# A change to a kernel

A Trainium2 kernel in Tile for eight cores. Each change is traced through the code before it is run; then its result is given, and at the end why.

## The inputs

From the reference program:

~~~python
D_MODEL = 1024
BATCH = 1
SEQ = 2048
DEPTH = 1
DEC_BATCH = 1
DEC_SEQ = 512
PAST_LEN = 128
N_MIXERS = 4
D_FF = 4 * D_MODEL
EPS = 1e-6
POOL_WINDOWS = (2, 4, 8, 16)
N_POOL_GROUPS = len(POOL_WINDOWS)
POOL_GROUP = D_MODEL // N_POOL_GROUPS
CONV_WIDTH = 31
SGU_WIDTH = D_MODEL
SGU_HEADS = 4
SGU_HEAD_DIM = SGU_WIDTH // SGU_HEADS
SGU_CHUNK = 128
FNET_GROUPS = 4
FNET_GROUP = D_MODEL // FNET_GROUPS
N_POOL_LAYERS = (DEPTH - 0 + N_MIXERS - 1) // N_MIXERS
N_CONV_LAYERS = (DEPTH - 1 + N_MIXERS - 1) // N_MIXERS
N_SGU_LAYERS = (DEPTH - 2 + N_MIXERS - 1) // N_MIXERS
N_FNET_LAYERS = (DEPTH - 3 + N_MIXERS - 1) // N_MIXERS
kernel_name = "interleaved_pool_conv_sgu_fourier_encoder"
_drawn_inputs = setup_float32
def setup_float32(seed: int = 0) -> dict:
    key = jax.random.key(0)
    ks = jax.random.split(key, 32)
    D = D_MODEL
    def nrm(k, shape, scale):
        return jax.random.normal(k, shape, jnp.float32) * scale
    def gain(k, shape):
        return 1.0 + 0.05 * jax.random.normal(k, shape, jnp.float32)
    return {
        "x_prompt": nrm(ks[0], (BATCH, SEQ, D), 1.0),
        "x_sample": nrm(ks[1], (DEC_BATCH, DEC_SEQ, D), 1.0),
        "norm_mix_g": gain(ks[2], (DEPTH, D)),
        "norm_mlp_g": gain(ks[3], (DEPTH, D)),
        "w_up": nrm(ks[4], (DEPTH, D, D_FF), D ** -0.5),
        "w_down": nrm(ks[5], (DEPTH, D_FF, D), D_FF ** -0.5),
        "final_norm_g": gain(ks[6], (D,)),
        "pool_w": nrm(ks[7], (N_POOL_LAYERS, N_POOL_GROUPS, POOL_GROUP, POOL_GROUP), POOL_GROUP ** -0.5),
        "pool_scale": gain(ks[8], (N_POOL_LAYERS, D)),
        "conv_w_in": nrm(ks[9], (N_CONV_LAYERS, D, 2 * D), D ** -0.5),
        "conv_b_in": nrm(ks[10], (N_CONV_LAYERS, 2 * D), 0.02),
        "conv_dw": nrm(ks[11], (N_CONV_LAYERS, CONV_WIDTH, D), CONV_WIDTH ** -0.5),
        "conv_dw_b": nrm(ks[12], (N_CONV_LAYERS, D), 0.02),
        "conv_ln_g": gain(ks[13], (N_CONV_LAYERS, D)),
        "conv_ln_b": nrm(ks[14], (N_CONV_LAYERS, D), 0.02),
        "conv_w_out": nrm(ks[15], (N_CONV_LAYERS, D, D), D ** -0.5),
        "conv_b_out": nrm(ks[16], (N_CONV_LAYERS, D), 0.02),
        "sgu_w_in": nrm(ks[17], (N_SGU_LAYERS, D, 2 * SGU_WIDTH), D ** -0.5),
        "sgu_b_in": nrm(ks[18], (N_SGU_LAYERS, 2 * SGU_WIDTH), 0.02),
        "sgu_ln_g": gain(ks[19], (N_SGU_LAYERS, SGU_WIDTH)),
        "sgu_ln_b": nrm(ks[20], (N_SGU_LAYERS, SGU_WIDTH), 0.02),
        "sgu_ws": nrm(ks[21], (N_SGU_LAYERS, SGU_HEADS, SGU_CHUNK, SGU_CHUNK), SGU_CHUNK ** -0.5),
        "sgu_bs": gain(ks[22], (N_SGU_LAYERS, SGU_HEADS, SGU_CHUNK)),
        "sgu_w_out": nrm(ks[23], (N_SGU_LAYERS, SGU_WIDTH, D), SGU_WIDTH ** -0.5),
        "sgu_b_out": nrm(ks[24], (N_SGU_LAYERS, D), 0.02),
        "fnet_w_out": nrm(ks[25], (N_FNET_LAYERS, D, D), D ** -0.5),
        "fnet_b_out": nrm(ks[26], (N_FNET_LAYERS, D), 0.02),
    }
def setup_float32(seed=0):
    import zlib
    import numpy as np
    out = dict(_drawn_inputs(seed))
    spreads = {}
    factors = {}
    for name, (base, spread) in spreads.items():
        noise = np.random.default_rng([zlib.crc32(name.encode()), seed]).standard_normal(out[name].shape)
        drawn = base * np.exp(spread * noise) if base else spread * noise
        out[name] = __import__('jax').numpy.asarray(drawn.astype(out[name].dtype))
    for name, factor in factors.items():
        out[name] = (out[name] * factor).astype(out[name].dtype)
    return out
def setup_inputs():
    return {k: jnp.asarray(v).astype(jnp.bfloat16) for k, v in setup_float32(0).items()}
~~~

## The kernel

This version passes the check below.

~~~python
from contextlib import ExitStack
import ml_dtypes
import numpy as np
import concourse.bass as bass
from concourse import mybir
from concourse.libnrt import PhysicalAddress, get_dma_mask_from_physical, physical_to_logical_core_id
D = 1024
F = 4096
S_P = 2048
S_S = 512
NP_ = 256
NS_ = 64
NT = NP_ + NS_
WINS = (2, 4, 8, 16)
EPS = 1e-6
KT = D // 128
FT = F // 128
DS = D // 2 + 1
ROWS = (128, 128, 112)
REACH = (((0, 136, 0),), ((120, 256, 0),), ((0, 8, 0), (248, 320, 8)))
WID = (136, 136, 80)
PITCH = (144, 144, 80)
BOFF = (0, 4 * PITCH[0], 4 * (PITCH[0] + PITCH[1]))
NBAND = 4 * sum(PITCH)
TOEP = 144
NSTAT = 4 * TOEP
NEND = 4 * WID[2] + NS_
def input_shard_spec():
    return {}
def _rank0_of(arm):
    first = arm.logical - arm.logical % 8
    for k in range(128):
        if physical_to_logical_core_id(k, arm.node_id_4) == first:
            return PhysicalAddress.from_phys(k, node_id=arm.node_id_4)
    raise AssertionError(first)
def _inside(g, t, lo, hi, win):
    a, b = np.maximum(t - win // 2, lo), np.minimum(t + win // 2, hi)
    return (g >= a) & (g < b), b - a
def _table():
    r, t = np.arange(128)[:, None], np.arange(TOEP)[None] - 8
    stat = [_inside(r, t, -999, 999, win)[0] / win - (r == t) for win in WINS]
    ends = np.zeros((8, ROWS[2], NEND), np.float32)
    for pid in range(8):
        own = 256 * pid
        rows_s = min(max(64 * pid - 8, 0), S_S - 80) + np.arange(80)[:, None]
        rows_p = np.concatenate([max(own - 8, 0) + np.arange(16), min(own + 248, S_P - 16) + np.arange(16)])[:, None]
        cols_s = 64 * pid + np.arange(64)[None]
        cols_p = own + np.concatenate([np.arange(8), 248 + np.arange(8)])[None]
        mine = (rows_p >= own) & (rows_p < own + 256)
        for w, win in enumerate(WINS):
            o = w * WID[2]
            full, cnt = _inside(rows_s, cols_s, 0, S_S, win)
            ends[pid, :80, o + 16:o + 80] = full / cnt - (rows_s == cols_s)
            full, cnt = _inside(rows_p, cols_p, 0, S_P, win)
            ends[pid, 80:, o:o + 16] = full / cnt - mine * _inside(rows_p, cols_p, -9999, 9999, win)[0] / win
        ends[pid, :80, 4 * WID[2]:] = rows_s == cols_s
    return np.concatenate(stat, 1).astype(ml_dtypes.bfloat16), ends.astype(ml_dtypes.bfloat16)
def kernel(tc, ins, outs):
    nc = tc.nc
    bf, f32 = mybir.dt.bfloat16, mybir.dt.float32
    AF, OP = mybir.ActivationFunctionType, mybir.AluOpType
    ENG = mybir.EngineType
    ts = bass.ts
    stat_np, ends_np = _table()
    stat_t = nc.inline_tensor(stat_np, name="band_table")
    ends_t = nc.inline_tensor(ends_np, name="ends_table")
    x_p, x_s = ins["x_prompt"][0], ins["x_sample"][0]
    w_up = ins["w_up"][0].rearrange("(k p) f -> p k f", p=128)
    w_dn = ins["w_down"][0].rearrange("(k p) d -> p k d", p=128)
    pool_w = ins["pool_w"][0].rearrange("g (c p) e -> p (g c) e", p=128)
    out_p, out_s = outs[0][0], outs[1][0]
    with ExitStack() as st:
        E = st.enter_context
        c = E(tc.sbuf_pool(name="c", bufs=1))
        wup_pool = E(tc.sbuf_pool(name="wup", bufs=5))
        wk = E(tc.sbuf_pool(name="wk", bufs=3))
        ps = E(tc.psum_pool(name="ps", bufs=8))
        pro = tc.sbuf_pool(name="pro", bufs=1)
        pr = pro.__enter__()
        def bank():
            return ps.tile([128, 512], f32, name="mm")
        pw = pr.tile([128, 8, 256], bf, name="pw")
        gv = pr.tile([24, 128], bf, name="gv")
        scb = pr.tile([128, D], bf, name="scb")
        xt = [pr.tile([128, D], bf, name=f"xt{r}") for r in range(3)]
        stat = c.tile([128, NSTAT], bf, name="stat")
        ends = pr.tile([ROWS[2], NEND], bf, name="ends")
        ident = c.tile([128, 128], bf, name="ident")
        nc.gpsimd.memset(ident[:], 0.0)
        nc.gpsimd.affine_select(out=ident[:], in_=ident[:], compare_op=OP.not_equal, fill=1.0, base=0, pattern=[[-1, 128]], channel_multiplier=1)
        ident = ident[:]
        for i, n in enumerate(("norm_mix_g", "norm_mlp_g")):
            nc.gpsimd.dma_start(out=gv[8 * i:8 * i + 8], in_=ins[n][0].rearrange("(k p) -> k p", p=128))
        nc.gpsimd.dma_start(out=gv[16:24], in_=ins["final_norm_g"].rearrange("(k p) -> k p", p=128))
        for arm in tc.SwitchCoreId([ENG.SP]):
            rank = arm.logical % 8
            own, s0 = 256 * rank, min(max(64 * rank - 8, 0), S_S - 80)
            before, after = max(own - 8, 0), min(own + 248, S_P - 16)
            nc.sync.dma_start(out=xt[0][:], in_=x_p[own:own + 128, :])
            nc.sync.dma_start(out=xt[1][:], in_=x_p[own + 128:own + 256, :])
            nc.sync.dma_start(out=xt[2][0:80], in_=x_s[s0:s0 + 80, :])
            nc.sync.dma_start(out=xt[2][80:96], in_=x_p[before:before + 16, :])
            nc.sync.dma_start(out=xt[2][96:112], in_=x_p[after:after + 16, :])
            nc.sync.dma_start(out=scb[0:32, 0:512], in_=ins["pool_scale"][0:1, 0:512].to_broadcast([32, 512]))
            nc.sync.dma_start(out=stat[:], in_=stat_t[:, :])
            nc.sync.dma_start(out=ends[:], in_=ends_t[rank])
        nc.sync.dma_start(out=pw[:, 0:4], in_=pool_w[:, 0:4])
        nc.sync.dma_start(out=scb[:, 512:D], in_=ins["pool_scale"][0:1, 512:D].to_broadcast([128, 512]))
        nc.sync.dma_start(out=pw[:, 4:8], in_=pool_w[:, 4:8])
        wub = []
        wdn = c.tile([128, FT, D], bf, name="wdn")
        def load_up(b):
            t = wup_pool.tile([128, KT, 512], bf, name="wub")
            for h in range(2 if b < 3 else 1):
                ks = slice(4 * h, 4 * h + 4) if b < 3 else slice(0, KT)
                nc.sync.dma_start(out=t[:, ks], in_=w_up[:, ks, ts(b, 512)])
            wub.append(t)
        for b in range(FT // 4):
            load_up(b)
        for h in range(2):
            for b in range(4):
                nc.sync.dma_start(out=wdn[:, ts(b, 8), ts(h, 512)], in_=w_dn[:, ts(b, 8), ts(h, 512)])
        g3b = c.tile([128, D], bf, name="g3b")
        nc.sync.dma_start(out=g3b[:], in_=ins["final_norm_g"].rearrange("(o d) -> o d", o=1).to_broadcast([128, D]))
        warm = c.tile([128, 512], bf, name="warm")
        nc.vector.memset(warm[:], 1.0)
        ones = warm[:, 0:128]
        epst = c.tile([128, 1], f32, name="epst")
        nc.vector.memset(epst[:], EPS)
        ssq = pr.tile([128, 6], f32, name="ssq")
        nc.vector.memset(ssq[:], 1.0)
        rest = pr.tile([128, 3], f32, name="rest")
        rms = pr.tile([128, 4], f32, name="rms")
        nc.scalar.activation(out=rms[:, 3:4], in_=epst[:], func=AF.Sqrt)
        gcol = c.tile([128, 24], f32, name="gcol")
        pws = pr.tile([128, 8, 256], bf, name="pws")
        diag = c.tile([128, KT, 128], bf, name="diag")
        junk = pr.tile([128, D], bf, name="junk")
        junk2 = [pr.tile([128, 640], bf, name=f"junk2_{r}") for r in range(3)]
        s1 = pr.tile([128, 3], f32, name="s1")
        band = pr.tile([128, NBAND], bf, name="band")
        dT = pr.tile([128, KT, NT], bf, name="dT")
        sq2 = pr.tile([128, KT, NT], bf, name="sq2")
        pad = [c.tile([128, 128], bf, name=f"pad{i}") for i in range(4)]
        x2g = c.tile([128, KT, NT], bf, name="x2g")
        x2r = c.tile([128, KT, NT], bf, name="x2r")
        a2T = c.tile([128, FT, NT], bf, name="a2T")
        xtok = [c.tile([128, KT, 128], bf, name=f"xtok{i}") for i in range(2)]
        s2b = c.tile([128, NT], f32, name="s2b")
        rms2 = c.tile([128, NT], f32, name="rms2")
        def dve_square(r, part, a, b):
            nc.vector.scalar_tensor_tensor(out=junk2[r][0:ROWS[r], 0:b - a], in0=xt[r][0:ROWS[r], a:b], scalar=1.0,
                                           in1=xt[r][0:ROWS[r], a:b], op0=OP.mult, op1=OP.mult,
                                           accum_out=ssq[0:ROWS[r], part:part + 1])
        def act_square(r, part, a, b):
            nc.scalar.activation(out=junk[0:ROWS[r], a:b], in_=xt[r][0:ROWS[r], a:b], func=AF.Square,
                                 accum_out=ssq[0:ROWS[r], part:part + 1])
        def invert(r):
            nc.vector.reciprocal(s1[0:ROWS[r], r:r + 1], rms[0:ROWS[r], r:r + 1])
        def scale_band(r, w0, w1):
            n = ROWS[r]
            to = band[0:n, BOFF[r] + w0 * PITCH[r]:BOFF[r] + w1 * PITCH[r]]
            if r < 2:
                to = to.rearrange("p (w c) -> p w c", w=w1 - w0)[:, :, 0:WID[r]]
                fr = stat[:, w0 * TOEP:w1 * TOEP].rearrange("p (w c) -> p w c", w=w1 - w0)[:, :, 8 - 8 * r:8 - 8 * r + WID[r]]
            else:
                fr = ends[:, w0 * WID[2]:w1 * WID[2]]
            nc.vector.tensor_scalar(out=to, in0=fr, scalar1=s1[0:n, r:r + 1], scalar2=None, op0=OP.mult)
        with tc.manual_schedule(engines={ENG.PE, ENG.DVE, ENG.Activation, ENG.Pool}):
            wp = bank()
            def spin(n):
                for i in range(n):
                    nc.tensor.matmul(wp[:], lhsT=ones, rhs=warm[:], start=True, stop=True)
            for p in range(32, 128, 32):
                nc.gpsimd.tensor_copy(scb[p:p + 32, 0:512], scb[0:32, 0:512])
            def scale_pool(eng, a, n, half=None):
                cols = slice(0, 256) if half is None else ts(half, 128)
                eng.tensor_tensor(
                    out=pws[:, a:a + n, cols].rearrange("p (g c) e -> p g c e", c=2),
                    in0=pw[:, a:a + n, cols].rearrange("p (g c) e -> p g c e", c=2),
                    in1=scb[:, 128 * a:128 * (a + n)].rearrange("p (g c e) -> p g c e", g=n // 2, c=1)[:, :, :, cols].to_broadcast([128, n // 2, 2, 256 if half is None else 128]),
                    op=OP.mult)
            px, pd = {}, {}
            def place(e, homes=None, rs=(0, 1, 2)):
                if e not in px:
                    px[e] = [(0, NT, home[e] if e < 2 else bank(), 0)] if homes is None else [(0, 192, homes[0], 320), (192, NT, homes[1], 320)]
                for r in rs:
                    a, b = ((0, 128), (128, 256), (256, 320))[r]
                    for lo, hi, t, at in px[e]:
                        l, h = max(lo, a), min(hi, b)
                        if l >= h:
                            continue
                        rhs = ident[:, l - a:h - a] if r < 2 else ends[0:80, 4 * WID[2]:]
                        n = ROWS[r] if r < 2 else 80
                        nc.tensor.matmul(t[:, at + l - lo:at + h - lo], lhsT=xt[r][0:n, ts(e, 128)], rhs=rhs,
                                         start=(l == lo and e != 4), stop=False, skip_group_check=True)
            pd[5] = wp
            for k in range(2, 5):
                pd[k] = bank()
            home = [bank(), bank()]
            early = ((0, None), (1, None), (2, (pd[2], pd[3])), (3, (pd[4], pd[5])), (4, home))
            pd[0], pd[1] = bank(), bank()
            spin(6)
            for r in range(2):
                if r:
                    spin(1)
                for e, homes in early:
                    place(e, homes, (r,))
            def root(r):
                n = ROWS[r]
                nc.scalar.activation(out=rms[0:n, r:r + 1], in_=ssq[0:n, 2 * r:2 * r + 1], func=AF.Sqrt, scale=1.0 / D, bias=rest[0:n, r:r + 1])
            def share(r):
                n = ROWS[r]
                nc.vector.tensor_scalar(out=rest[0:n, r:r + 1], in0=ssq[0:n, 2 * r + 1:2 * r + 2], scalar1=1.0 / D, scalar2=EPS, op0=OP.mult, op1=OP.add)
            act_square(0, 0, 0, 512)
            dve_square(0, 1, 512, D)
            share(0)
            act_square(1, 2, 0, 448)
            dve_square(1, 3, 448, D)
            root(0)
            act_square(2, 4, 0, 608)
            dve_square(2, 5, 608, D)
            share(1)
            share(2)
            gps = pd[0][:, NT:NT + 24]
            nc.tensor.matmul(gps, lhsT=gv[:], rhs=ident[0:24, 0:24], start=True, stop=True, skip_group_check=True)
            for e, homes in early:
                place(e, homes, (2,))
            root(1)
            root(2)
            nc.scalar.activation(out=gcol[:], in_=gps, func=AF.Copy)
            invert(0)
            scale_band(0, 0, 4)
            invert(1)
            invert(2)
            scale_band(1, 0, 1)
            scale_band(2, 0, 4)
            scale_band(1, 1, 4)
            scale_pool(nc.vector, 0, 2, 0)
            scale_pool(nc.gpsimd, 0, 2, 1)
            for h in range(2):
                scale_pool(nc.gpsimd, 2, 2, h)
            for g in range(2, 4):
                scale_pool(nc.gpsimd, 2 * g, 2)
            def pooled(k, r):
                for i, (a, b, o) in enumerate(REACH[r]):
                    o += BOFF[r] + (k // 2) * PITCH[r]
                    nc.tensor.matmul(pd[k][:, a:b], lhsT=xt[r][0:ROWS[r], ts(k, 128)], rhs=band[0:ROWS[r], o:o + b - a],
                                     start=(r == 0 and k not in (2, 3, 4, 5)), stop=(r == 2 and i == 1), skip_group_check=True)
            def drain_pooled(k):
                if k % 2:
                    nc.scalar.activation(out=dT[:, k], in_=pd[k][:, 0:NT], func=AF.Copy, scale=gcol[:, k:k + 1])
                else:
                    nc.vector.tensor_scalar(out=dT[:, k], in0=pd[k][:, 0:NT], scalar1=gcol[:, k:k + 1], scalar2=None, op0=OP.mult)
            def fold(b, a):
                nc.vector.tensor_tensor(out=sq2[:, a], in0=sq2[:, a], in1=sq2[:, b], op=OP.add)
            def mix(e):
                g = e // 2
                for cc in range(2):
                    for lo, hi, t, at in px[e]:
                        nc.tensor.matmul(t[:, at:at + hi - lo], lhsT=pws[:, 2 * g + cc, ts(e % 2, 128)], rhs=dT[:, 2 * g + cc, lo:hi],
                                         start=False, stop=(cc == 1), skip_group_check=True)
            def settle(e):
                for lo, hi, t, at in px[e]:
                    nc.scalar.activation(out=x2r[:, e, lo:hi], in_=t[:, at:at + hi - lo], func=AF.Copy)
                nc.vector.tensor_scalar(out=x2g[:, e], in0=x2r[:, e], scalar1=gcol[:, 8 + e:9 + e], scalar2=None, op0=OP.mult)
                if e % 2 or e == 6:
                    nc.vector.tensor_tensor(out=sq2[:, e], in0=x2r[:, e], in1=x2r[:, e], op=OP.mult)
                else:
                    nc.gpsimd.tensor_tensor(out=sq2[:, e], in0=x2r[:, e], in1=x2r[:, e], op=OP.mult)
            for k in range(6):
                pooled(k, 0)
            for ks in ((0, 1), (2, 3, 4, 5)):
                for r in (1, 2):
                    for k in ks:
                        pooled(k, r)
                        if r == 2:
                            drain_pooled(k)
            zz = []
            def up_k(ft, k):
                b = wub[ft // 4]
                nc.tensor.matmul(zz[ft][:, 0:NT], lhsT=b[:, k, ts(ft % 4, 128)], rhs=x2g[:, k], start=(k == 0), stop=(k == KT - 1))
            def more_pooled(k):
                pd[k] = bank()
                for r in range(3):
                    pooled(k, r)
                drain_pooled(k)
            mix(0)
            mix(1)
            more_pooled(6)
            settle(0)
            settle(1)
            mix(2)
            settle(2)
            more_pooled(7)
            mix(3)
            settle(3)
            zz.append(bank())
            zz.append(bank())
            for k in range(KT):
                for ft in range(2):
                    up_k(ft, k)
                for e in {1: (4,), 2: (5,), 3: (6, 7)}.get(k, ()):
                    if e > 4:
                        place(e)
                    mix(e)
                    settle(e)
            for j in range(4, KT):
                nc.gpsimd.tensor_scalar(out=diag[:, j], in0=ident, scalar1=gcol[:, 16 + j:17 + j], scalar2=None, op0=OP.mult)
            for t in pad:
                nc.gpsimd.memset(t[:], 0.0)
            def up_evac(ft):
                t = wk.tile([128, NT], bf, name="relu")
                nc.vector.scalar_tensor_tensor(out=t[:], in0=zz[ft][:, 0:NT], scalar=0.0, in1=s2b[:], op0=OP.max, op1=OP.mult)
                nc.scalar.activation(out=a2T[:, ft], in_=t[:], func=AF.Square)
            def up(ft):
                zz.append(bank())
                for k in range(KT):
                    up_k(ft, k)
            fold(7, 6)
            fold(5, 4)
            fold(6, 4)
            fold(3, 2)
            fold(1, 0)
            fold(2, 0)
            fold(4, 0)
            up(2)
            up(3)
            q = bank()
            nc.tensor.matmul(q[:, 0:NT], lhsT=ones, rhs=sq2[:, 0], start=True, stop=True)
            nc.scalar.activation(out=rms2[:], in_=q[:, 0:NT], func=AF.Sqrt, scale=1.0 / D, bias=epst[:])
            nc.vector.reciprocal(s2b[:], rms2[:])
            for ft in range(4):
                up_evac(ft)
            blocks = [(ci, bd, bt) for ci in range(2) for bd in range(4) for bt in range(4)]
            for ft in range(4, FT):
                up(ft)
                up_evac(ft)
                for ci, bd, bt in blocks[32 * (ft - 4) // (FT - 4):32 * (ft - 3) // (FT - 4)]:
                    t0 = 128 * ci + 32 * bt
                    nc.vector.transpose(out=xtok[ci][32 * bt:32 * bt + 32, :, 32 * bd:32 * bd + 32],
                                        in_=x2r[32 * bd:32 * bd + 32, :, t0:t0 + 32])
            pro.__exit__(None, None, None)
            rvp = E(tc.sbuf_pool(name="rvp", bufs=1, reuse_waits="tile"))
            near = [rvp.tile([128, 3, D], bf, name=f"near{i}") for i in range(2)]
            far = [rvp.tile([128, 4, D], bf, name=f"far{i}") for i in range(2)]
            near.append(rvp.tile([128, 2, DS], f32, name="near2"))
            far.append(rvp.tile([128, 2, DS], f32, name="far2"))
            os_near = rvp.tile([128, 2, D], bf, name="os_near")
            os_far = rvp.tile([128, 2, D], bf, name="os_far")
            ysend = rvp.tile([64, DS], f32, name="ysend")
            ysend_y = ysend[:].bitcast(bf)
            nc.gpsimd.memset(near[2][:], 0.0)
            nc.gpsimd.memset(far[2][:], 0.0)
            shared = [t[:] for t in near + far]
            cc = E(tc.collective(replica_groups=[list(range(8))], shared_outs=shared, sems=7))
            GROUPS = (((1, 2, 3, 4, 5, 6, 7),), ((1, 2), (3, 4, 5), (6, 7)), ((1, 2), (3, 4, 5), (6, 7)))
            FIRST = (0, 1, 4)
            def slot(ci, r):
                if ci < 2:
                    return near[ci][:, r - 1] if r < 4 else far[ci][:, r - 4]
                if r < 4:
                    return near[2][64:128, 0] if r == 3 else near[2][64 * (r - 1):64 * r, 1]
                return far[2][64 * (r % 2):64 * (r % 2) + 64, (r - 4) // 2]
            def send(ci, src, a, b, first=False, last=False):
                for arm in tc.SwitchCoreId([ENG.Pool]):
                    rank = arm.logical % 8
                    if rank == 0:
                        if first:
                            cc.wait_entry_barrier(synchronizes=shared)
                        if last:
                            for g, ranks in enumerate(GROUPS[ci]):
                                cc.wait_inc(cc.sems[FIRST[ci] + g], (3 if ci == 2 else 1) * sum(16 if r < 4 else 8 for r in ranks),
                                            acquire=[near[0][:], far[0][:]] if ci == 0 else [slot(ci, r) for r in ranks])
                        continue
                    to = _rank0_of(arm)
                    dst = slot(ci, rank)[:, a:b]
                    sem = cc.sems[FIRST[ci] + [g for g, ranks in enumerate(GROUPS[ci]) if rank in ranks][0]]
                    cc.remote_dma(dst, src[:, a:b], remote_sem=sem, pid=to.pnc, routing_id=to.rid,
                                  dma_engine_mask=get_dma_mask_from_physical(arm.pa.phys, to.phys))
            def store(*pairs):
                for arm in tc.SwitchCoreId([ENG.SP]):
                    if arm.logical % 8 == 0:
                        for to, fr in pairs:
                            nc.sync.dma_start(out=to, in_=fr)
            def gather(ci, yo):
                send(ci, yo, 0, D, first=(ci == 0), last=True)
                dst = out_p.rearrange("(r c p) d -> c p r d", c=2, p=128)[ci]
                if ci == 0:
                    store((dst[:, 0], yo[:]), (dst[:, 1:4], near[0][:]), (dst[:, 4:8], far[0][:]))
                else:
                    store((dst[:, 0], yo[:]), (dst[:, 1:3], near[1][:, 0:2]), (dst[:, 3], near[1][:, 2]),
                          (dst[:, 4:6], far[1][:, 0:2]), (dst[:, 6:8], far[1][:, 2:4]))
            def down(j, c0, n, mid):
                m = bank()
                fuse = c0 == 256 and j == KT - 1
                if fuse:
                    nc.tensor.matmul(m[:, 0:n], lhsT=ident, rhs=x2r[:, j, c0:c0 + n], start=True, stop=False)
                for f in range(FT):
                    nc.tensor.matmul(m[:, 0:n], lhsT=wdn[:, f, ts(j, 128)], rhs=a2T[:, f, c0:c0 + n],
                                     start=(f == 0 and not fuse), stop=(f == FT - 1))
                    if f == 20 and mid:
                        mid()
                u = wk.tile([128, 128], bf, name="u") if n == 128 else pad[j % 2]
                sq = pad[2] if fuse else wk.tile([128, 128], bf, name="sq")
                if fuse:
                    nc.scalar.activation(out=sq[:, 0:n], in_=m[:, 0:n], func=AF.Square)
                    nc.scalar.activation(out=u[:, 0:n], in_=m[:, 0:n], func=AF.Copy)
                else:
                    nc.vector.tensor_tensor(out=u[:, 0:n], in0=m[:, 0:n], in1=x2r[:, j, c0:c0 + n], op=OP.add)
                    nc.scalar.activation(out=sq[:, 0:n], in_=u[:, 0:n], func=AF.Square)
                return u, sq
            def add_up(j, sq, acc):
                if j == 0:
                    nc.gpsimd.tensor_copy(acc[0][:, 0:64], sq[:, 0:64])
                elif j < KT - 1:
                    nc.gpsimd.tensor_tensor(out=acc[j == KT - 2][:, 0:64], in0=acc[0][:, 0:64], in1=sq[:, 0:64], op=OP.add)
            def to_rows(j, ug, bds):
                to = ysend_y[:, 0:D].rearrange("p (k d) -> p k d", d=128)
                for bd in bds:
                    for bt in range(2):
                        nc.vector.transpose(out=to[32 * bt:32 * bt + 32, j - 1:j + 1, 32 * bd:32 * bd + 32],
                                            in_=ug[32 * bd:32 * bd + 32, :, 32 * bt:32 * bt + 32])
            def post(j, u, sq, y, ss, acc):
                if j == KT - 1:
                    nc.tensor.matmul(ss[:, 0:1], lhsT=acc[1][:], rhs=ones[:, 0:1], start=True, stop=False)
                    nc.tensor.matmul(ss[:, 0:1], lhsT=sq[:], rhs=ones[:, 0:1], start=False, stop=True)
                nc.tensor.matmul(y[:, ts(j - 4, 128)], lhsT=u[:], rhs=diag[:, j], start=True, stop=True)
            def root3(n, ss):
                r3 = wk.tile([128, 1], f32, name="r3")
                nc.scalar.activation(out=r3[0:n], in_=ss[0:n, 0:1], func=AF.Sqrt, scale=1.0 / D, bias=epst[0:n])
                return r3
            z = c.tile([128, D], bf, name="z")
            zg = c.tile([128, D], bf, name="zg")
            def down_rows(ci):
                yo = c.tile([128, D], bf, name=f"yo{ci}")
                ss = wk.tile([128, 4], f32, name="ss")
                xr = xtok[ci][:].rearrange("p k d -> p (k d)")
                for h in range(2):
                    m = bank()
                    hs = ts(h, 512)
                    for f in range(FT):
                        nc.tensor.matmul(m[:], lhsT=a2T[:, f, ts(ci, 128)], rhs=wdn[:, f, hs], start=(f == 0), stop=(f == FT - 1))
                    nc.vector.tensor_tensor(out=z[:, hs], in0=m[:], in1=xr[:, hs], op=OP.add)
                    nc.scalar.activation(out=yo[:, hs], in_=z[:, hs], func=AF.Square, accum_out=ss[:, h:h + 1])
                    eng = nc.vector if h else nc.gpsimd
                    eng.tensor_tensor(out=zg[:, hs], in0=z[:, hs], in1=g3b[:, hs], op=OP.mult)
                    if h == 0:
                        nc.vector.tensor_scalar(out=ss[:, 2:3], in0=ss[:, 0:1], scalar1=1.0 / D, scalar2=EPS, op0=OP.mult, op1=OP.add)
                r3 = wk.tile([128, 1], f32, name="r3")
                nc.scalar.activation(out=r3[:], in_=ss[:, 1:2], func=AF.Sqrt, scale=1.0 / D, bias=ss[:, 2:3])
                def rest():
                    s3 = wk.tile([128, 1], f32, name="s3")
                    nc.vector.reciprocal(s3[:], r3[:])
                    nc.scalar.activation(out=yo[:, 0:512], in_=zg[:, 0:512], func=AF.Copy, scale=s3[:])
                    nc.vector.tensor_scalar(out=yo[:, 512:1024], in0=zg[:, 512:1024], scalar1=s3[:], scalar2=None, op0=OP.mult)
                    gather(ci, yo)
                return rest
            def scale_rows(eng, to, fr, h=None):
                s3 = fr[:, D // 2:DS]
                fr = fr.bitcast(bf)[:, 0:D] if h is None else fr.bitcast(bf)[:, ts(h, 512)]
                if eng is nc.scalar:
                    eng.activation(out=to, in_=fr, func=AF.Copy, scale=s3)
                else:
                    eng.tensor_scalar(out=to, in0=fr, scalar1=s3, scalar2=None, op0=OP.mult)
            def sample_post(j, y, ss):
                if j == 5:
                    nc.scalar.activation(out=ysend_y[:, 512:768], in_=y[0:64, 0:256], func=AF.Copy)
                elif j == 6:
                    nc.scalar.activation(out=ysend_y[:, 768:896], in_=y[0:64, 256:384], func=AF.Copy)
                    send(2, ysend, 256, 448)
                elif j == 7:
                    r3 = root3(64, ss)
                    nc.vector.tensor_copy(ysend_y[:, 896:D], y[0:64, 384:512])
                    nc.vector.reciprocal(ysend[:, D // 2:DS], r3[0:64])
                    send(2, ysend, 448, DS, last=True)
                    dst = out_s.rearrange("(s q) d -> q s d", q=128)
                    scale_rows(nc.vector, os_near[0:64, 0], ysend[:])
                    for h in range(2):
                        scale_rows(nc.vector, os_near[:, 1, ts(h, 512)], near[2][:, 1], h)
                    scale_rows(nc.scalar, os_near[64:128, 0], near[2][64:128, 0])
                    for h in range(2):
                        scale_rows(nc.vector, os_far[:, h], far[2][:, h])
                    store((out_s[0:64], os_near[0:64, 0]), (out_s[64:192, 0:512], os_near[:, 1, 0:512]),
                          (out_s[64:192, 512:D], os_near[:, 1, 512:D]), (dst[:, 2], os_far[:, 0]),
                          (out_s[192:256], os_near[64:128, 0]), (dst[:, 3], os_far[:, 1]))
            down_rows(0)()
            later = [down_rows(1)]
            pend = None
            y = bank()
            ss = bank()
            acc = (wk.tile([128, 128], f32, name="acc"), pad[3])
            ug = ready = None
            for j in range(KT):
                u, sq = down(j, 256, 64, pend)
                pend = None
                while later:
                    later.pop()()
                add_up(j, sq, acc)
                if ready:
                    to_rows(*ready)
                    ready = None
                    if j == 4:
                        send(2, ysend, 0, 256)
                if j < 4:
                    if j % 2 == 0:
                        ug = wk.tile([128, 2, 64], bf, name="ug")
                    nc.scalar.activation(out=ug[:, j % 2], in_=u[:, 0:64], func=AF.Copy, scale=gcol[:, 16 + j:17 + j])
                    if j % 2:
                        ready = (j, ug, range(4))
                    continue
                def pend(a=(j, u, sq, y, ss, acc)):
                    post(*a)
                    sample_post(a[0], y, ss)
            pend()
~~~

## The check

Each version is built for the chip and then run in the instruction-level simulator with its race detector on. The run must end, and the outputs must be finite and agree with the reference within bounds. A version can fail by a data race, a semaphore race, a deadlock, NaN or inf, wrong values, a read of memory that it has not written, or a refusal by the build. The simulator fills memory that was never written with NaN and refuses most reads of bytes that still belong to an earlier tile. Tile gives a tile its slot at its first write; tiles of one tag take their slots in the order in which the code first writes them, while other ready work may be reordered; a deadlock over slots is found when the kernel is built.

## Change 1, to the kernel above

~~~diff
--- before.py
+++ after.py
@@ -370,7 +370,7 @@
                             cc.wait_entry_barrier(synchronizes=shared)
                         if last:
                             for g, ranks in enumerate(GROUPS[ci]):
-                                cc.wait_inc(cc.sems[FIRST[ci] + g], (3 if ci == 2 else 1) * sum(16 if r < 4 else 8 for r in ranks),
+                                cc.wait_inc(cc.sems[FIRST[ci] + g], (2 if ci == 2 else 1) * sum(16 if r < 4 else 8 for r in ranks),
                                             acquire=[near[0][:], far[0][:]] if ci == 0 else [slot(ci, r) for r in ranks])
                         continue
                     to = _rank0_of(arm)
@@ -468,7 +468,7 @@
                     nc.scalar.activation(out=ysend_y[:, 512:768], in_=y[0:64, 0:256], func=AF.Copy)
                 elif j == 6:
                     nc.scalar.activation(out=ysend_y[:, 768:896], in_=y[0:64, 256:384], func=AF.Copy)
-                    send(2, ysend, 256, 448)
+                    send(2, ysend, 0, 448)
                 elif j == 7:
                     r3 = root3(64, ss)
                     nc.vector.tensor_copy(ysend_y[:, 896:D], y[0:64, 384:512])
@@ -500,8 +500,6 @@
                 if ready:
                     to_rows(*ready)
                     ready = None
-                    if j == 4:
-                        send(2, ysend, 0, 256)
                 if j < 4:
                     if j % 2 == 0:
                         ug = wk.tile([128, 2, 64], bf, name="ug")
~~~

### Trace

1. Hunk one: in `send`, the `cc.wait_inc` multiplier for `ci == 2` goes from 3 to 2; it touches `cc.sems[4..6]` on rank 0's Pool queue. Hunk two: at `j == 6`, `send(2, ysend, 256, 448)` becomes `send(2, ysend, 0, 448)`; it touches `ysend` columns 0:448 and the remote slots `near[2]`/`far[2]`. Hunk three: the `send(2, ysend, 0, 256)` at `j == 4`, after `to_rows`, is removed.

2. Number of sends with `ci == 2`. Before: columns 0:256, 256:448 and 448:513, three remote DMAs per sender. After: 0:448 and 448:513, two per sender. `DS = 1024 // 2 + 1 = 513`, so the union is 0:513 without gap or overlap.

3. Semaphore totals. `GROUPS[2] = ((1, 2), (3, 4, 5), (6, 7))`. `FIRST[2] = 4`, so the sems are 4, 5, 6 of 7. The wait per sender is 16 for r < 4 and 8 otherwise. Group 0: 2*(16+16) = 64, received 2 DMAs * 32 = 64. Group 1: 2*(16+8+8) = 64. Group 2: 2*(8+8) = 32. Does the increment per DMA depend on its size in columns? The 16 or 8 was the same for widths 256, 192 and 65 under the factor 3, and for D wide bf16 rows in `ci < 2`; the partition count of 64 is unchanged, and the engine mask comes from `arm.pa.phys` and `to.phys`, not from the width. The waits are met only by the full sum, so no partial fill can pass them.

4. Who writes `ysend` 0:448 fp32 before the send? In bf16 these are 0:896. `to_rows(j, ug, bds)` writes `to[..., j-1:j+1, ...]`: for j=1, bf16 0:256; for j=3, 256:512. `ready` set at j=1 is consumed at j=2; set at j=3, consumed at j=4, where `to_rows(*ready)` still stands. So 0:512 bf16 is written by the end of iteration 4. At `sample_post(5)`, `ysend_y[:, 512:768]`; at `sample_post(6)`, `ysend_y[:, 768:896]`. `pend` from j=5 runs within `down(6)`, pend from j=6 within `down(7)`, f == 20. All are earlier in the code than the send. Four transposes for bd times two for bt cover 64 rows.

5. Does Tile order the Pool DMA after the VectorE transposes? The `src[:, a:b]` operand names `ysend` columns 0:448, overlapping the `ysend_y` bitcast view of the same tile; dependencies follow tile accesses. The old first send relied on exactly such a dependency on `to_rows` and the old second one on the ScalarE copies; the merged one joins both kinds. The last write, `ysend_y[:, 896:D]`, lies in fp32 448:512 and misses the send's range; `ysend[:, 512:513]` likewise.

6. Did the removed send order anything else? Order on Pool after removal: `add_up` j = 4, 5, 6, then the sends. `later.pop()()` runs at j=0, so `gather(1)` precedes any `ci == 2` send in both versions. The entry barrier sits in `send(0, first=True)` on rank 0, unchanged. Could a sender write before rank 0 has zeroed `near[2]`? The memsets precede the `tc.collective` that takes `shared_outs=shared`, and the sends only move later.

7. Rank 0 path. At the removed send rank 0 merely did `continue` with neither flag set. Its wait still sits in the j=7 call with `acquire=[slot(2, r) ...]`, before the `scale_rows` reads of `near[2]` and `far[2]`. `s3 = fr[:, D // 2:DS]` arrives in the 448:513 send, counted in the wait.

8. Operand legality: `slot(2, rank)[:, 0:448]` is a [64, 448] fp32 slice of a [.., 513] row, 1792 bytes per partition; the destination starts at partition 0 or 64, as before. For rank 3, `near[2][64:128, 0]`; for rank 4, `far[2][0:64, 0]`. Source shape is [64, 448], matching. Descriptor count is one run per row.

9. Two DMAs from one sender share one semaphore. The Trainium skill's DMA page warns that a shared semaphore's intermediate value does not tell which bytes have landed; here the wait demands all increments of all DMAs of the group, so no intermediate value is trusted.

10. Weighing: no fault found. The riskiest new access is the later send's read of `ysend` 0:256, closed by `to_rows(*ready)` in iterations 2 and 4 and the tracked dependency; the riskiest count is closed by 2 sends against factor 2. The forecast is that the check passes, with less overlap of transfer and compute.

Verdict before the run: it passes the check (chance of passing: 94 in 100).

### Result

The version passed the check.

## Why change 1 passed

A near version deadlocked:

~~~text
concourse.bass_interp.DeadlockException: Deadlock detected!
 Core 0 deadlocked waiting for Sem96 (barrier_Pool_Activation_PE_DVE_SP_gather), sem=1 is_ge 4 in instruction I-24782
 Core 0 deadlocked waiting for Sem106 (collective_5_88), sem=64 is_ge 96 in instruction I-33900
~~~

From that version to this one:

~~~diff
--- before.py
+++ after.py
@@ -371,5 +371,5 @@
                         if last:
                             for g, ranks in enumerate(GROUPS[ci]):
-                                cc.wait_inc(cc.sems[FIRST[ci] + g], (3 if ci == 2 else 1) * sum(16 if r < 4 else 8 for r in ranks),
+                                cc.wait_inc(cc.sems[FIRST[ci] + g], (2 if ci == 2 else 1) * sum(16 if r < 4 else 8 for r in ranks),
                                             acquire=[near[0][:], far[0][:]] if ci == 0 else [slot(ci, r) for r in ranks])
                         continue
~~~

The easiest place to break is the count that rank 0 announces. Merging the column sends 0:256 and 256:448 into `send(2, ysend, 0, 448)` leaves two remote DMAs per sender, 0:448 and 448:513. The line that keeps this right is `(2 if ci == 2 else 1) * sum(16 if r < 4 else 8 for r in ranks)`. It announces 64, 64 and 32 on the three semaphores of `GROUPS[2]`.

The near version differs only in that factor, 3, and announces 96, 96 and 48. Its message shows `sem=64 is_ge 96` on `collective_5_88`, likely `cc.sems[5]`, group `(3, 4, 5)`: 2*(16+8+8) = 64 arrived, 96 expected. The other line, a gather barrier with `sem=1 is_ge 4`, is likely a consequence. The settled rule is that `cc.wait_inc` itself executes nothing by default: rank 0's later reads of the `acquire` slots wait for the count, and the kernel's end waits for every announced count. An announced total above what senders add can therefore never be met.

The other risk is the data. The merged send reads fp32 columns 0:448, bf16 0:896, of `ysend`. `to_rows` fills 0:512 at j = 2 and j = 4, and `sample_post` fills 512:768 and 768:896 before the send in the code.

On a chip. No chip run of this version is shown, and a pass in the simulator leaves that open.

The trace in hindsight. Steps 2 and 3 decided it: two sends per sender give 64, 64 and 32, which factor 2 matches; the near version's 64 against 96 confirms that counting. Step 4 closes the data risk. One phrase in step 1 is false: "on rank 0's Pool queue". By the settled fact, `cc.wait_inc` executes nothing by default and holds no engine; the later reads of the `acquire` slots, the `scale_rows` calls, do the waiting. Step 7's "Its wait still sits in the j=7 call" needs the same correction: only the announcement sits there, and the wait falls on those reads. Step 5 relied on Tile's tracking through the `bitcast` view, and step 6 on what the opening of `tc.collective` orders; neither mechanism is printed. The pass fits both, in the simulator only. Step 3's doubt, whether the increment depends on width, is settled there too: the wider send still adds 16 or 8.

To carry over. When remote sends that share a semaphore are merged or split, recount sends per sender and check that the total announced by `cc.wait_inc` equals what arrives; then check that every column of the merged send is written before it.
